# A change to a kernel

A Trainium2 kernel in raw Bass. Each change is traced through the code before it is run; then its result is given, and at the end why.

## The inputs

From the reference program:

~~~python
D_MODEL = 1024
BATCH = 1
SEQ = 512
DEPTH = 2
DEC_BATCH = 8
DEC_SEQ = 1
PAST_LEN = 1024
PAGE_SIZE = 128
N_HEADS = 16
QK_NOPE = 64
QK_ROPE = 32
V_HEAD = 64
Q_LORA = 384
KV_LORA = 256
ROPE_THETA = 10000.0
ATTN_SCALE = (QK_NOPE + QK_ROPE) ** -0.5
Q_BLOCK = 128
POOL_WINDOWS = (2, 4, 8, 16)
N_POOL_GROUPS = len(POOL_WINDOWS)
POOL_GROUP_WIDTH = D_MODEL // N_POOL_GROUPS
POOL_CTX = max(POOL_WINDOWS) - 1
N_EXPERTS = 16
N_EXPERT_GROUPS = 4
EXPERTS_PER_GROUP = N_EXPERTS // N_EXPERT_GROUPS
TOP_K = 2
D_EXPERT = 512
N_MIXERS = 2
N_MLA_LAYERS = (DEPTH + 1) // 2
N_POOL_LAYERS = DEPTH // 2
ALPHA = (2 * DEPTH) ** 0.25
BETA = (8 * DEPTH) ** -0.25
LN_EPS = 1e-5
RMS_EPS = 1e-6
kernel_name = 'mla_pool_hybrid_shared_router_moe_deepnorm_step'
~~~

The reference program's inputs, by name, type and shape:

~~~text
x_prompt: float32 [1, 512, 1024]
x_sample: float32 [8, 1, 1024]
cache_ckv: float32 [1, 80, 128, 256]
cache_krope: float32 [1, 80, 128, 32]
state_pool: float32 [1, 8, 15, 1024]
page_table: int32 [8, 8]
w_dq: float32 [1, 1024, 384]
g_q: float32 [1, 384]
w_uq: float32 [1, 384, 1536]
w_dkv: float32 [1, 1024, 288]
g_kv: float32 [1, 256]
w_uk: float32 [1, 256, 16, 64]
w_uv: float32 [1, 256, 16, 64]
w_o: float32 [1, 1024, 1024]
w_pool: float32 [1, 4, 256, 256]
pool_scale: float32 [1, 1024]
w_router: float32 [1024, 16]
router_bias: float32 [16]
w_gate: float32 [2, 16, 1024, 512]
w_up: float32 [2, 16, 1024, 512]
w_down: float32 [2, 16, 512, 1024]
ln1_g: float32 [2, 1024]
ln1_b: float32 [2, 1024]
ln2_g: float32 [2, 1024]
ln2_b: float32 [2, 1024]
~~~

## The kernel

This version passes the check below. Parts that the changes do not touch are left out, as marked.

~~~python
from contextlib import ExitStack
import numpy as np
import concourse.bass as bass
from concourse import mybir
D = 1024
SEQ = 512
DB = 8
TOK = SEQ + DB
P = 128
NT = SEQ // P + 1
KD = D // P
H, NOPE, ROPE, VH = 16, 64, 32, 64
PAIRS = H // 2
QL, KVL = 384, 256
MQ, MKV = QL // P, KVL // P
# ... lines 16 to 21 stand in the diff
WINDOWS = (2, 4, 8, 16)
ALPHA = 4.0 ** 0.25
SCALE = HQ ** -0.5
LN_EPS, RMS_EPS = 1e-5, 1e-6
BIG = 1e30
HALF = TOK // 2
# ... lines 28 to 36 left out
AXX = mybir.AxisListType.X
def rows_of(i):
    return P if i < NT - 1 else DB
def constants():
    parts, place, at = [], {}, 0
    def put(name, a, *dims):
        nonlocal at
        full = np.zeros((P, int(np.prod(a.shape[1:]))), np.float32)
        full[:a.shape[0]] = a.reshape(a.shape[0], -1)
        parts.append(full)
        place[name] = (at, dims or a.shape[1:])
        at += full.shape[1]
# ... lines 49 to 62 left out
    def natural(t):
        out = np.zeros((P, NT, half), np.float32)
        for j in range(NT):
            out[:rows_of(j), j] = t[P * j:P * j + rows_of(j)]
        return out
# ... lines 68 to 74 stand in the diff
    for g, w in enumerate(WINDOWS):
        for c in range(BAND):
            for r in range(max(0, c - w + 1), min(P, c + 1)):
                band[r, 0, g, c] = 1.0 / min(c + 1, w)
# ... lines 79 to 95 left out
    put("real_row", (i < DB).astype(np.float32)[:, None])
    put("no_row", (i >= DB).astype(np.float32)[:, None])
    put("over_k", rowwise(np.arange(NOV)))
    put("even_k", rowwise(np.arange(0, NOV, 2)))
# ... lines 100 to 105 stand in the diff
    with ctx:
        def sem(name):
            return ctx.enter_context(nc.semaphore(name))
        def sb(name, shape, dt=F32):
            return ctx.enter_context(nc.sbuf_tensor(name, shape, dt))
# ... lines 111 to 117 stand in the diff
        arena = sb("arena", [P, 15152])
        PS = ctx.enter_context(nc.psum_tensor("PS", [P, 4096], F32))
        def view(buf, off, *dims):
            n = int(np.prod(dims))
            ap = buf[:, off:off + n]
            if len(dims) == 2:
                return ap.rearrange("p (a b) -> p a b", a=dims[0])
            if len(dims) == 3:
                return ap.rearrange("p (a b c) -> p a b c", a=dims[0], b=dims[1])
            return ap
        def const(name):
            off, dims = place[name]
# ... lines 130 to 133 left out
        def bank(b, *dims, off=0):
            return view(PS, 512 * b + off, *(dims or (512,)))
        ident, ones, before = const("ident"), const("ones"), const("before")
        rope_q, cos_k, sin_k = const("rope_q"), const("cos_k"), const("sin_k")
        causal, own_sample = const("causal"), const("own_sample")
        band, band_s, own_s = const("band"), const("band_s"), const("own_s")
        slot0, slot_over, steps = const("slot0"), const("slot_over"), const("steps")
        before_e, earlier, prefer = const("before_e"), const("earlier"), const("prefer")
# ... lines 142 to 147 left out
        R0, R1 = ring
# ... lines 149 to 161 left out
        probT = view(R1, 2048, 2, 512)
        wqn = view(R1, 6936, MQ, 2 * HQ)
        wuq = view(R1, 7512, MQ, 256)
        wuk = view(R1, 8280, MKV, P)
# ... lines 166 to 185 stand in the diff
        qr = view(arena, 14936, DB, H)
        xe = [view(arena, 768 * s, CAP // 32, D // 4) for s in range(2)]
        xeT = [view(arena, 2048 + 768 * s, KD, CAP) for s in range(2)]
        sg = [view(arena, 3584 + 384 * s, KF, CAP) for s in range(2)]
# ... lines 190 to 224 left out
        rsum = view(small, 44, 8)
        rinv = view(small, 52, 8)
        s_mneg, s_sum, s_inv = view(small, 60, 1), view(small, 61, 1), view(small, 62, 1)
        bn = view(small, 66, NT, 12)
# ... lines 229 to 236 stand in the diff
        ZSTEP = -(-(TILES + 2) // (PAIRS - 2))
        xs = nc.dram_tensor("expert_rows", (ZSTEP * (PAIRS - 2) * CAP, D), F32).ap()
        yd = nc.dram_tensor("expert_out", (TILES * CAP, D), F32).ap()
        c_ld, wdq_ld, wdkv_ld, gain_ld, wuv_ld, router_ld, wo_ld = (
            sem(n) for n in ("c_ld", "wdq_ld", "wdkv_ld", "gain_ld", "wuv_ld", "router_ld", "wo_ld"))
        x_ld = [sem(f"x_ld{i}") for i in range(NT)]
# ... lines 243 to 249 stand in the diff
        latent_st = sem("latent_st")
        passed = sem("passed")
        pool_out = sem("pool_out")
        xt_ps = sem("xt_ps")
        xt_ev = [sem("xt_ev_dve"), sem("xt_ev_act")]
        cq_ps, cq_copied, cq_squared, cq_sum, rq_std, cq_done = (
            sem(n) for n in ("cq_ps", "cq_copied", "cq_squared", "cq_sum", "rq_std", "cq_done"))
        kraw_zero, kv_ps, kv_ss, kv_std, kv_ready, kr_ready, ck_ps, ck_ev = (
            sem(n) for n in ("kraw_zero", "kv_ps", "kv_ss", "kv_std", "kv_ready", "kr_ready",
                             "ck_ps", "ck_ev"))
        dve_step = sem("dve_step")
        wq_even, wq_odd, q_ps, q_ev, for_act, act_ev = (
            sem(n) for n in ("wq_even", "wq_odd", "q_ps", "q_ev", "for_act", "act_ev"))
        s_ps, min_set, exp_set, t_ps, o_ps, rinv_set, o_ev = (
            sem(n) for n in ("s_ps", "min_set", "exp_set", "t_ps", "o_ps", "rinv_set", "o_ev"))
        pt_ev = [sem("pt_ev_dve"), sem("pt_ev_act")]
        ql_ps, qb_set, tp_ps, sc_ps, new_masked, smin_set, sexp_set, sinv_set = (
            sem(n) for n in ("ql_ps", "qb_set", "tp_ps", "sc_ps", "new_masked", "smin_set",
                             "sexp_set", "sinv_set"))
        tp_ev = [sem("tp_ev_dve"), sem("tp_ev_act")]
        spT_ps, spT_ev, pv_ps, onat_set, ol_ps, ol_ev, uv_ps, uv_ev = (
            sem(n) for n in ("spT_ps", "spT_ev", "pv_ps", "onat_set", "ol_ps", "ol_ev", "uv_ps", "uv_ev"))
        mix_ps = sem("mix_ps")
        ln_z, ln_out = ([sem(f"{n}_{L}") for L in range(2)] for n in ("ln_z", "ln_out"))
        ln_agg, ln_std, ln_rstd, ln_nrm, ln_gam = (sem(n) for n in ("ln_agg", "ln_std", "ln_rstd", "ln_nrm", "ln_gam"))
        turn_ps, turn_ev = sem("turn_ps"), sem("turn_ev")
        lg_zero, lg_ps, lg_exp, sel_set, cnt_ps, idx_set, tab_set, scat, xscaled = (
            sem(n) for n in ("lg_zero", "lg_ps", "lg_exp", "sel_set", "cnt_ps", "idx_set", "tab_set",
                             "scat", "xscaled"))
        gath = [sem(f"gath{s}") for s in range(3)]
        diag_set, sum_ps, last_gath3, last_gath4 = (sem(n) for n in ("diag_set", "sum_ps", "last_gath3", "last_gath4"))
        last_gath, last_rows = gath + [last_gath3, last_gath4], (96, 96, 64, 32, 32)
        def expert_sems(L):
            two = ("wg_ld", "wu_ld", "wd_ld", "xe_ld", "y_st", "gate_ps", "up_ps", "down_ps")
            one = ("xeT_set", "sg_set", "h_set", "yT_set", "back_ps", "y_set")
            return {n: [sem(f"{n}{s}_{L}") for s in range(2)] for n in two} | {n: sem(f"{n}_{L}") for n in one}
        S = [expert_sems(0), expert_sems(1)]
# ... lines 287 to 290 left out
        page_bank = [4, 5, 3]
# ... lines 292 to 295 left out
        def hold(eng, s, value):
            eng.wait_ge(s, value)
            if not isinstance(value, int):
                eng.sem_inc(passed, 1)
        @block.sync
        def _(sp):
            sp.dma_start(C[:, 0:P], t["consts"][:, 0:P]).then_inc(x_ld[0], 16)
            for i in range(4):
# ... lines 304 to 310 stand in the diff
            sp.dma_start(gkv, bcast(t["g_kv"][0])).then_inc(gain_ld, 16)
            sp.dma_start(page_ids[0:1, :], t["page_table"].rearrange("b n -> (b n)").unsqueeze(0)).then_inc(pt_ld, 16)
            def load_pair(j):
                sp.dma_start(wqn, t["w_uq"][0].rearrange("(m p) n -> p m n", p=P)[:, :, bass.ds(2 * HQ * j, 2 * HQ)]
# ... lines 315 to 319 left out
            sp.dma_start(wr[:, :, :], t["w_router"].rearrange("(k p) n -> p k n", p=P)).then_inc(router_ld, 16)
# ... lines 321 to 328 left out
            for i in range(4):
                sp.dma_start(t["o_ckv_p"][0, 0, P * i:P * (i + 1), :], ckv[:, i, :]).then_inc(latent_st, 16)
                sp.dma_start(t["o_kr_p"][0, 0, P * i:P * (i + 1), :], krot[:, i, :]).then_inc(latent_st, 16)
            sp.dma_start(t["o_ckv_s"][0, :, 0, :], ckv[0:DB, 4, :]).then_inc(latent_st, 16)
            sp.dma_start(t["o_kr_s"][0, :, 0, :], krot[0:DB, 4, :]).then_inc(latent_st, 16)
            sp.dma_start(t["o_pool_s"][0, :, 0:CTX - 1, :], t["state_pool"][0, :, 1:CTX, :]).then_inc(out_st, 16)
# ... lines 335 to 348 stand in the diff
                sp.wait_ge(wq_odd, j)
                sp.wait_ge(for_act, 4 * j - 2)
                load_pair(j)
                sp.dma_start(xs[bass.ds(ZSTEP * CAP * (j - 2), ZSTEP * CAP), :].rearrange("(a p) d -> p a d", p=CAP),
# ... lines 353 to 364 stand in the diff
                    sp.wait_ge(*gate_free)
                sp.dma_start(wg[s], t["w_gate"][L, bass.ds(e, 1), :, :].rearrange("a (p k) f -> p (a k) f", p=P)
                             ).then_inc(q["wg_ld"][s], 16)
                if up_free:
                    sp.wait_ge(*up_free)
                sp.dma_start(wu[s], t["w_up"][L, bass.ds(e, 1), :, :].rearrange("a (p k) f -> p (a k) f", p=P)
                             ).then_inc(q["wu_ld"][s], 16)
                if down_free:
                    sp.wait_ge(*down_free)
                sp.dma_start(wd[s], t["w_down"][L, bass.ds(e, 1), :, :].rearrange("a (k p) d -> p (a k) d", p=P)
                             ).then_inc(q["wd_ld"][s], 16)
# ... lines 376 to 382 stand in the diff
                    sp.wait_ge(S[0]["xe_ld"][1], 64 * (nh + 1))
                    sp.dma_start(pscale, bcast(t["pool_scale"][0])).then_inc(st_ld, 16)
                    sp.dma_start(state[0:DB * CTX, :], t["state_pool"][0].rearrange("b c d -> (b c) d")).then_inc(st_ld, 16)
                    for slot, rows in ((0, 64), (1, 64), (2, 32)):
                        sp.wait_ge(gath[slot], rows)
# ... lines 388 to 406 left out
        def _(pe):
# ... lines 408 to 511 left out
            def attend(p, odd, par, meanwhile):
                def turned(i):
# ... lines 514 to 570 left out
            def latent_q():
                pe.wait_ge(ln_z[0], 4)
                for j in range(PAIRS):
                    for c in range(MKV):
                        for at in (0, 64):
# ... lines 576 to 643 stand in the diff
                            last = nc.tensor.matmul(bank(3, PAIRS, DB, 2, off=256)[at:at + 64, j, :, :],
                                                    wuv[:, c, P * j + at:P * j + at + 64], olat[:, c, :, 2 * j:2 * j + 2],
                                                    start=(c == 0), stop=(c == MKV - 1))
# ... lines 647 to 698 left out
            def router(L, i):
# ... lines 700 to 703 left out
                pe.wait_ge(turn_ev, turns[0])
                if i == 0:
                    pe.wait_ge(lg_zero, L + 1)
# ... lines 707 to 713 stand in the diff
            def counts(L):
                pe.wait_ge(sel_set, L + 1)
                nc.tensor.matmul(bank(6, NT * E, off=128), before, r_sel, start=True, stop=True)
                last = nc.tensor.matmul(bank(6, NT * E, off=208), ones, r_sel, start=True, stop=True)
                last.then_inc(cnt_ps, 1)
            def experts(L):
# ... lines 720 to 767 left out
                nh = pe.value_load(n_half[0:1, 0:1], min_val=E // 2, max_val=TILES // 2)
                with pe.Fori(0, nh) as u:
                    for s in range(2):
                        tile(u, s)
# ... lines 772 to 787 stand in the diff
            mix(0, 4)
            router(0, 4)
            counts(0)
# ... lines 791 to 830 left out
        def _(pool_e):
# ... lines 832 to 844 left out
            with pool_e.Fori(1, PAIRS) as j:
                hold(pool_e, wqn_ld, 16 * (j + 1))
                hold(pool_e, q_ps, 4 * j - 2)
# ... lines 848 to 861 stand in the diff
                    hold(pool_e, gb_ld[L][1], 32)
# ... lines 863 to 875 stand in the diff
                q = S[L]
                hold(pool_e, idx_set, 2 * (L + 1))
                hold(pool_e, zero_st, 16 * (PAIRS - 1))
                hold(pool_e, ln_out[L], NT)
                for i in range(NT):
                    for idx in (idx_a, idx_b):
                        pool_e.indirect_dma_start(
                            xs[:, :], bass.IndirectOffsetOnAxis(ap=idx[0:rows_of(i), i:i + 1], axis=0),
                            X[0:rows_of(i), i, :], None).then_inc(scat, 16)
                hold(pool_e, scat, 160 * (L + 1))
                if L == 0:
                    hold(pool_e, q["xeT_set"], 1)
                    pool_e.dma_start(gb[:, 0, :], bcast(t["ln1_g"][1])).then_inc(gb_ld[1][0], 16)
                    pool_e.dma_start(gb[:, 1, :], bcast(t["ln1_b"][1])).then_inc(gb_ld[1][0], 16)
# ... lines 890 to 893 left out
                def gather(i):
# ... lines 895 to 897 left out
                    for idx, y in ((idx_a, ya), (idx_b, yb)):
                        pool_e.indirect_dma_start(y[s][0:n, :], None, yd[:, :],
                                                  bass.IndirectOffsetOnAxis(ap=idx[0:n, i:i + 1], axis=0)).then_inc(gath[s], 16)
# ... lines 901 to 925 left out
        def _(act):
# ... lines 927 to 931 left out
            for n in range(2 * MQ):
                act.wait_ge(cq_copied, n + 1)
                part = (slice(None), n // 2, slice(HALF * (n % 2), HALF * (n % 2 + 1)))
                nc.scalar.activation(sq[part], cq[part], ACT.Square).then_inc(cq_squared, 1)
            act.wait_ge(c_ld, 16)
            for i in range(NT):
# ... lines 938 to 945 left out
                if i == 0:
                    for hf in range(2):
                        act.wait_ge(cq_sum, hf + 1)
                        nc.scalar.activation(rq[:, HALF * hf:HALF * (hf + 1)], bank(hf, HALF), ACT.Sqrt, scale=1.0 / QL,
                                             bias=rms_eps).then_inc(rq_std, 1)
# ... lines 951 to 963 left out
            def exps(p, par):
                for i in (3, 2, 1, 0):
                    act.wait_ge(min_set, 8 * p + 4 * par + scored(i))
                    c = 4 * par + i
                    nc.scalar.activation(prob[:, i, 0:P * (i + 1)], score(i), ACT.Exp, scale=-1.0,
                                         bias=mneg[:, c:c + 1], accum_out=rsum[:, c:c + 1]).then_inc(exp_set, 1)
            def take_probs(p, par, i):
                act.wait_ge(t_ps, 8 * p + 4 * par + 4 - i)
                nc.scalar.activation(probT[:, 1, 0:P * (i + 1)], bank(6, P * (i + 1)), ACT.Copy).then_inc(pt_ev[1], 1)
            def take_heads(p, n):
                act.wait_ge(for_act, n)
                nc.scalar.activation(oT[:, bass.ds(p, 1), 0:SEQ], bank(7, 1, SEQ), ACT.Copy).then_inc(act_ev, 1)
# ... lines 976 to 1000 left out
            def take_turn(dst, src_dims, cols=None):
                n = turns[0]
                turns[0] += 1
                act.wait_ge(turn_ps, n + 1)
                src = bank(turn_bank[n % 3], *src_dims)
                nc.scalar.activation(dst, src if cols is None else src[:, :, 0:cols], ACT.Copy).then_inc(turn_ev, 1)
            def deviation(L, which, k, i=None):
# ... lines 1008 to 1010 left out
                nc.scalar.activation(std[0:n, i:i + 1], mv[0:n, i, 1:2], ACT.Sqrt, bias=ln_eps[0:n, :]).then_inc(ln_std, 1)
            def normalise(L, i):
                n = rows_of(i)
                deviation(L, 1, i)
                act.wait_ge(ln_rstd, i + 1)
                nc.scalar.activation(X[0:n, i, :], X[0:n, i, :], ACT.Identity, scale=rstd[0:n, i:i + 1],
# ... lines 1017 to 1023 stand in the diff
                    for c in range(4):
                        act.dma_start(xe[s][32 * c:32 * (c + 1), :, :],
                                         xs[first, 256 * c:256 * (c + 1)].rearrange("(a j) d -> j a d", j=32)
                                         ).then_inc(q["xe_ld"][s], 16)
                act.wait_ge(lg_ps, L + 1)
                nc.scalar.activation(r_exp, bank(6, NT * E), ACT.Exp, scale=-1.0).then_inc(lg_exp, 1)
                act.wait_ge(tab_set, 2 * L + 2)
                nh = act.value_load(n_half[0:1, 0:1], min_val=E // 2, max_val=TILES // 2)
                act.sem_inc(q["y_set"], 1)
                for s in range(2):
                    act.sem_inc(q["y_st"][s], 16)
# ... lines 1035 to 1037 left out
                for i in range(NT):
                    n = rows_of(i)
                    nc.scalar.activation(X[0:n, i, :], X[0:n, i, :], ACT.Copy, scale=ALPHA).then_inc(xscaled, 1)
                def store(tl, s, count):
                    act.wait_ge(q["back_ps"], tl + 2)
                    act.wait_ge(q["y_st"][s], count)
                    nc.scalar.activation(ys[s][0:CAP, 0:512], bank(4)[0:CAP, :], ACT.Copy).then_inc(q["y_set"], 1)
                    act.wait_ge(q["y_set"], 2 * tl + 4)
                    act.dma_start(yd[bass.ds(CAP * tl, CAP), :], ys[s][0:CAP, :]).then_inc(q["y_st"][s], 16)
                def tile(u, s, more):
# ... lines 1048 to 1055 left out
                    nc.scalar.activation(yT[:, 0:4, :], bank(4, 4, CAP), ACT.Copy).then_inc(q["yT_set"], 1)
                tile(0, 0, False)
                tile(0, 1, True)
                with act.Fori(1, nh) as u:
# ... lines 1060 to 1091 stand in the diff
            deviation(0, 0, 4)
            take_rows(0, 4)
            experts(0)
            for step in range(2 * NT + 1):
# ... lines 1096 to 1114 left out
        def _(dve):
            chain = [0]
            def link(ins):
                chain[0] += 1
                ins.then_inc(dve_step, 1)
                dve.wait_ge(dve_step, chain[0])
            def mark(ins):
                chain[0] += 1
                ins.then_inc(dve_step, 1)
# ... lines 1124 to 1130 left out
            for i in range(NT):
                dve.wait_ge(xt_ps, 2 * i + 1)
                v.tensor_copy(XT[:, 0:4, P * i:P * i + rows_of(i)], bank((2 * i) % 4, 4, P)[:, :, 0:rows_of(i)]).then_inc(xt_ev[0], 1)
# ... lines 1134 to 1138 left out
            for i in range(NT):
# ... lines 1140 to 1147 left out
                if i >= 1 and i <= MQ:
                    m = i - 1
                    ins = v.scalar_tensor_tensor(out=cq[:, m, :], in0=cq[:, m, :], scalar=gq[:, m:m + 1], in1=rq,
# ... lines 1151 to 1166 left out
            v.tensor_copy(kT[1][0:64, :], ckT[0:64, 2, 0:SEQ]).then_inc(kr_ready, 1)
            def take_q(j, parity, hf, n):
# ... lines 1169 to 1172 left out
                ins = v.tensor_tensor(qT[parity][:, HALF * hf:HALF * (hf + 1)], ps, tab, ALU.mult)
                if hf:
# ... lines 1175 to 1178 left out
                    ins = v.tensor_tensor(qr[hi, :, bass.ds(2 * j + parity, 1)], ps[hi, c].unsqueeze(2),
                                          tab[hi, c].unsqueeze(2), ALU.mult)
                ins.then_inc(q_ev, 1)
# ... lines 1182 to 1192 left out
            def head_out(p, par):
                dve.wait_ge(exp_set, 8 * p + 4 * par + 4)
                v.reciprocal(rinv[:, 4 * par:4 * par + 4], rsum[:, 4 * par:4 * par + 4]).then_inc(rinv_set, 1)
                dve.wait_ge(rinv_set, 2 * p + par + 1)
                dve.wait_ge(o_ps, 2 * p + par + 1)
                v.tensor_tensor(osb[:, :, VH * par:VH * (par + 1)], bank(3, 4, VH, off=256 * par),
                                rinv[:, 4 * par:4 * par + 4].unsqueeze(2).to_broadcast([P, 4, VH]), ALU.mult).then_inc(o_ev, 1)
# ... lines 1200 to 1206 left out
                    head_out(p, par)
            for par in range(2):
                for hf in range(2):
                    take_q(0, par, hf, 2 * par + hf + 1)
# ... lines 1211 to 1260 stand in the diff
                    ins = v.tensor_copy(oT[part, :, SEQ:TOK].unsqueeze(3), bank(3, PAIRS, DB, 2, off=256)[part, :, :, e:e + 1])
                ins.then_inc(uv_ev, 1)
            def stats(L, which, i):
# ... lines 1264 to 1266 left out
                if which == 0:
                    dve.wait_ge(mix_ps, NT * L + i + 1)
                    if i < NT - 1:
                        v.scalar_tensor_tensor(out=x, in0=x, scalar=ALPHA, in1=view(PS, 1024 * (i % 2), D)[0:n, :],
                                               op0=ALU.mult, op1=ALU.add).then_inc(ln_z[L], 1)
                    else:
                        for g in range(4):
                            part = X[0:n, i, 256 * g:256 * (g + 1)]
                            ins = v.scalar_tensor_tensor(out=part, in0=part, scalar=ALPHA,
                                                         in1=bank(0, 256)[32 * g:32 * g + n, :], op0=ALU.mult, op1=ALU.add)
                        ins.then_inc(ln_z[L], 1)
                else:
# ... lines 1279 to 1283 left out
                    v.scalar_tensor_tensor(out=x, in0=yb[s][0:n, :], scalar=cb[0:n, i:i + 1], in1=x,
                                           op0=ALU.mult, op1=ALU.add).then_inc(ln_z[L], 1)
                dve.wait_ge(ln_z[L], k)
                for c in range(2):
                    ins = v.bn_stats(bn[0:n, i, 6 * c:6 * c + 6], X[0:n, i, 512 * c:512 * (c + 1)])
# ... lines 1289 to 1466 left out
            for i in range(NT - 1):
                v.tensor_scalar(diag[:, i, 0, :], ident, ca[:, i:i + 1], None, ALU.mult)
                ins = v.tensor_scalar(diag[:, i, 1, :], ident, cb[:, i:i + 1], None, ALU.mult)
            ins.then_inc(diag_set, 1)
            experts(1)
            def last_norm(k, i, halves):
                n = rows_of(i)
                x = X[0:n, i, :]
                for c in range(2):
                    ins = v.bn_stats(bn[0:n, i, 6 * c:6 * c + 6], halves[c])
# ... lines 1477 to 1479 left out
                src = x if i == 4 else view(PS, 512 * sum_at[i], D)
# ... lines 1481 to 1503 left out
def kernel(**inputs):
# ... lines 1505 to 1507 left out
    consts, place = constants()
# ... lines 1509 to 1518 left out
~~~

## The check

Each version is built for the chip and then run in the instruction-level simulator with its race detector on. The run must end, and the outputs must be finite and agree with the reference within bounds. A version can fail by a data race, a semaphore race, a deadlock, NaN or inf, wrong values, a read of memory that it has not written, or a refusal by the build. The simulator fills memory that was never written with NaN and refuses most reads of bytes that still belong to an earlier tile. The race detector takes semaphore waits and drains, with what follows from them, as order. Queue order serves between TensorE's matmuls and transposes, except in the row-tile case below; on another engine it does not order a compute instruction's write after an earlier compute instruction's read, whatever the distance. It also counts as data races, when nothing orders them, two engines on one PSUM bank and 32-partition quadrant, reads included; two matmuls from different row tiles of one tiling mode into one bank and quadrant; and two Pool instructions in which different Q7 cores both read or both write the same 16 partitions, the cores being counted from each operand's start partition. A wait on an engine's compute instruction covers its earlier compute instructions. Most reads of SBUF or PSUM bytes last written under another tensor's name are refused, padding included.

## Change 1, to the kernel above

~~~diff
--- before.py
+++ after.py
@@ -16,6 +16,8 @@
 HQ = NOPE + ROPE
 PAGE, NPAGES, NPHYS = 128, 8, 80
 PAST = PAGE * NPAGES
+BATCHES = DB // 2
+LATE = P + 64
 E, GROUPS, EPG, F = 16, 4, 4, 512
 KF = F // P
 CTX = 15
@@ -68,7 +70,11 @@
     put("cos_k", natural(cos))
     put("sin_k", natural(sin))
     put("causal", np.concatenate([np.zeros((P, SEQ - P)), np.where(i[None, :] > i[:, None], BIG, 0.0)], 1))
-    put("own_sample", np.broadcast_to(np.where(np.eye(DB) > 0, 0.0, BIG)[None], (H, DB, DB)))
+    own = np.full((P, BATCHES, DB), BIG)
+    for u in range(BATCHES):
+        for ab in range(2):
+            own[32 * ab:32 * ab + 32, u, 2 * u + ab] = 0.0
+    put("own_sample", own)
     band = np.zeros((P, 2, 4, BAND), np.float32)
     band_s = np.zeros((DB * CTX, 4, DB), np.float32)
     own_s = np.zeros((DB, 4, DB), np.float32)
@@ -100,6 +106,8 @@
     put("expert", rowwise(e))
     put("ln_eps", np.full((P, 1), LN_EPS))
     put("rms_eps", np.full((P, 1), RMS_EPS))
+    put("fold4", (i[:, None] % 32 == i[None, :] % 32))
+    put("fold2", (i[:, None] % 64 == np.arange(64)[None, :]))
     return np.concatenate(parts, 1).astype(np.float32), place
 def build(nc, t, consts_shape, place):
     ctx = ExitStack()
@@ -111,7 +119,8 @@
         ring = [sb("ring0", [P, 12288]), sb("ring1", [P, 12288])]
         X = sb("X", [P, NT, D])
         gb = sb("gb", [P, 4, D])
-        C = sb("C", list(consts_shape))
+        held = consts_shape[1] - LATE
+        C = sb("C", [P, held])
         wr = sb("wr", [P, KD, E])
         small = sb("small", [P, 272])
         ids = sb("ids", [P, 128], I32)
@@ -166,20 +175,24 @@
         qT = [view(R1, 8536, TOK), view(R1, 9056, TOK)]
         kT = [view(R1, 9576, SEQ), view(R1, 10088, SEQ)]
         osb = view(R1, 10600, 4, P)
-        ckp = [view(R1, at, NPAGES, KVL) for at in (3072, 0, 6144)]
-        krp = [view(R1, at, NPAGES, 4, ROPE) for at in (5120, 2048, 8192)]
-        kpT = view(R1, 9216, 3, PAST)
+        ckp = [[view(R1, 4096 * slot + 2048 * ab, NPAGES, KVL) for ab in range(2)] for slot in range(3)]
+        krp = view(R0, 10240, DB, 2, P)
         zero_src = view(R1, 11264, D)
         oT = view(arena, 0, PAIRS, TOK)
         ckv = view(arena, 4160, NT, KVL)
         ckT = view(arena, 5440, 3, TOK)
         XT = view(arena, 7168, KD, TOK)
-        xr = [[view(R0, 8192 + 1024 * s, KD, P) for s in range(2)], [view(arena, 7168 + 1024 * s, KD, P) for s in range(2)]]
+        xr = [[view(R1, 8192 + 1024 * (i % 2), KD, P) for i in range(NT - 1)] + [view(R0, 8192, KD, P)],
+              [view(arena, 7168 + 1024 * (i % 2), KD, P) for i in range(NT)]]
         wukT = view(arena, 7168, PAIRS, KVL)
         qlat = view(arena, 9216, MKV, DB, H)
         olat = view(arena, 9472, MKV, DB, H)
-        ps_s = view(arena, 9728, PAST + DB)
-        psT_s = view(arena, 10760, NPAGES + 1, H)
+        kpT = [[view(arena, 7168 + 1024 * c, PAST) for c in range(MKV)], [view(R0, 8192 + 1024 * c, PAST) for c in range(MKV)]]
+        krT = [view(C, place["rope_q"][0] + 256 * ab, 2, P) for ab in range(2)]
+        ps_s = view(arena, 9728, 512 + DB)
+        psT_s = view(arena, 10248, 4, P)
+        psT_new = view(arena, 10760, P)
+        qb = [view(arena, 10888 + 192 * a, 3, 2, 32) for a in range(2)]
         wuv = view(arena, 11328, MKV, D)
         cq = view(arena, 13376, MQ, TOK)
         qs = view(arena, 7000, PAIRS, 16)
@@ -229,8 +242,10 @@
         mv = view(small, 126, NT, 2)
         std, rstd, nmr = view(small, 136, NT), view(small, 141, NT), view(small, 146, NT)
         ca, cb = view(small, 152, NT), view(small, 158, NT)
-        qb = [view(arena, 10904 + 48 * s, 3, H) for s in range(3)]
         onat = view(arena, 13376, KVL)
+        qz = view(arena, 13632, DB, 4, 32)
+        fold4, fold2 = view(arena, 14656, P), view(arena, 14656 + P, 64)
+        s_min, s_other, s_total = view(small, 63, 1), view(small, 64, 1), view(small, 65, 1)
         page_ids = ids[:, 0:64]
         idx_a, idx_b = ids[:, 64:69], ids[:, 72:77]
         tile_ids, n_half = ids[:, 80:112], ids[:, 120:121]
@@ -243,7 +258,7 @@
         pt_ld, wqn_ld, wuk_ld, zero_set, zero_st = (
             sem(n) for n in ("pt_ld", "wqn_ld", "wuk_ld", "zero_set", "zero_st"))
         page_ld = [sem(f"page_ld{s}") for s in range(3)]
-        kr_ld, kr_dup = sem("kr_ld"), sem("kr_dup")
+        kr_ld, fold_ld = sem("kr_ld"), sem("fold_ld")
         gb_ld = [[sem(f"gb{w + 1}_ld_{L}") for w in range(2)] for L in range(2)]
         wp_ld, st_ld, wp_ready = sem("wp_ld"), sem("st_ld"), sem("wp_ready")
         out_st = sem("out_st")
@@ -304,7 +319,7 @@
                 sp.dma_start(X[:, i, :], t["x_prompt"][0, P * i:P * (i + 1), :]).then_inc(x_ld[i], 16)
             sp.dma_start(X[0:DB, 4, :], t["x_sample"][:, 0, :]).then_inc(x_ld[4], 16)
             sp.dma_start(wdq, t["w_dq"][0].rearrange("(k p) n -> p k n", p=P)).then_inc(wdq_ld, 16)
-            sp.dma_start(C[:, P:], t["consts"][:, P:]).then_inc(c_ld, 16)
+            sp.dma_start(C[:, P:], t["consts"][:, P:held]).then_inc(c_ld, 16)
             with nc.allow_non_contiguous_dma(reason="384 words"):
                 sp.dma_start(gq, t["g_q"][0].rearrange("(m p) -> p m", p=P)).then_inc(gain_ld, 16)
             sp.dma_start(wdkv, t["w_dkv"][0].rearrange("(k p) n -> p k n", p=P)).then_inc(wdkv_ld, 16)
@@ -335,14 +350,15 @@
             sp.wait_ge(wq_odd, 1)
             sp.wait_ge(for_act, 3)
             load_pair(1)
-            def load_pages(b, s):
-                for n in range(NPAGES):
-                    page = sp.value_load(page_ids[0:1, bass.ds(b * NPAGES + n, 1)], min_val=0, max_val=NPHYS - 1)
-                    sp.dma_start(ckp[s][:, n, :], t["cache_ckv"][0, bass.ds(page, 1), :, :].rearrange("a p d -> (a p) d")
-                                 ).then_inc(page_ld[s], 16)
+            def load_pages(u):
+                for ab in range(2):
+                    for n in range(NPAGES):
+                        at = (2 * u + ab) * NPAGES + n
+                        page = sp.value_load(page_ids[0:1, at:at + 1], min_val=0, max_val=NPHYS - 1)
+                        sp.dma_start(ckp[u % 3][ab][:, n, :],
+                                     t["cache_ckv"][0, bass.ds(page, 1), :, :].rearrange("a p d -> (a p) d")
+                                     ).then_inc(page_ld[u % 3], 16)
             sp.wait_ge(pt_ld, 16)
-            sp.wait_ge(cq_sum, 2)
-            load_pages(0, 0)
             sp.wait_ge(zero_set, 1)
             zeros = zero_src[0:CAP, :].unsqueeze(1)
             with sp.Fori(2, PAIRS) as j:
@@ -353,12 +369,15 @@
                              zeros.to_broadcast([CAP, ZSTEP, D])).then_inc(zero_st, 16)
             sp.dma_start(yd[E * CAP:, :].rearrange("(a p) d -> p a d", p=CAP), zeros.to_broadcast([CAP, NOV, D])
                          ).then_inc(zero_st, 16)
-            with sp.Fori(0, (DB - 2) // 3) as u:
-                for d in (1, 2, 3):
-                    sp.wait_ge(pv_ps, 3 * u + d)
-                    load_pages(3 * u + d, d % 3)
-            sp.wait_ge(pv_ps, DB - 1)
-            load_pages(DB - 1, 1)
+            sp.wait_ge(pv_ps, 1)
+            load_pages(0)
+            sp.dma_start(view(arena, 14656, LATE), t["consts"][:, held:]).then_inc(fold_ld, 16)
+            load_pages(1)
+            sp.wait_ge(zero_st, 16 * (PAIRS - 1))
+            sp.wait_ge(sc_ps, 1)
+            load_pages(2)
+            sp.wait_ge(pv_ps, 2)
+            load_pages(3)
             def load_expert(L, e, s, gate_free=None, up_free=None, down_free=None):
                 q = S[L]
                 if gate_free:
@@ -376,7 +395,7 @@
             for L in range(2):
                 q = S[L]
                 if L == 0:
-                    load_expert(0, 0, 1, gate_free=(pv_ps, DB + 2))
+                    load_expert(0, 0, 1, gate_free=(pv_ps, BATCHES + 1))
                     load_expert(0, 1, 0, gate_free=(mix_ps, NT), down_free=(lg_ps, 1))
                 else:
                     sp.wait_ge(S[0]["xeT_set"], 2 * nh + 1)
@@ -576,68 +595,78 @@
                             last = nc.tensor.matmul(bank(3, MKV, PAIRS, 16)[at:at + 64, c, j, :],
                                                     wukT[:, j, P * c + at:P * c + at + 64], qs[:, j, :], start=True, stop=True)
                 last.then_inc(ql_ps, 1)
-            def turn_pages(b, s, use):
-                pe.wait_ge(page_ld[s], 16 * NPAGES * use)
-                n = 0
+            def fold_rope():
+                pe.wait_ge(fold_ld, 16)
+                nc.tensor.matmul(bank(2, P), fold4, qr.rearrange("p b h -> p (b h)"), start=True, stop=True
+                                 ).then_inc(ql_ps, 1)
+            def turn_pages(u):
+                pe.wait_ge(page_ld[u % 3], 32 * NPAGES * (u // 3 + 1))
+                for n in range(10):
+                    N = 10 * u + n
+                    if n == 8:
+                        pe.wait_ge(kr_ld, 16 * NPAGES * DB)
+                    if N >= 3:
+                        pe.wait_ge(tp_ev[(N - 3) % 2], (N - 3) // 2 + 1)
+                    elif N == 2:
+                        pe.wait_ge(qb_set, 1)
+                    for a in range(4 if n < 8 else 2):
+                        if n < 8:
+                            ab, c, hf = n // 4, n // 2 % 2, n % 2
+                            src = ckp[u % 3][ab][:, 4 * hf + a, P * c:P * (c + 1)]
+                        else:
+                            src = krp[:, 2 * u + n - 8, a, :]
+                        last = nc.tensor.transpose(bank(page_bank[N % 3], 4, P)[:, a, :], src, ident)
+                    last.then_inc(tp_ps, 1)
+            def score_pages(u):
+                pe.wait_ge(tp_ev[0], 5 * u + 5)
+                pe.wait_ge(tp_ev[1], 5 * u + 5)
+                pe.wait_ge(qb_set, u + 1)
+                for c in range(MKV):
+                    for g in range(4):
+                        nc.tensor.matmul(bank(0)[32 * g:32 * g + 32, :], qb[u % 2][:, c, g % 2, :],
+                                         kpT[g % 2][c][:, 512 * (g // 2):512 * (g // 2 + 1)], start=(c == 0), stop=False)
+                for a in range(4):
+                    for g in range(4):
+                        nc.tensor.matmul(bank(0, 4, P)[32 * g:32 * g + 32, a, :], qz[:, 2 * u + g % 2, a, :],
+                                         krT[g % 2][:, g // 2, :], start=False, stop=(a == 3))
                 for c in range(3):
-                    if c == MKV:
-                        pe.wait_ge(kr_dup, b + 1)
-                    for hf in range(2):
-                        if n >= 3:
-                            pe.wait_ge(tp_ev[(n - 3) % 2], 3 * b + (n - 3) // 2 + 1)
-                        elif n == 2 and isinstance(b, int) and b == 0:
-                            pe.wait_ge(qb_set, 1)
-                        for a in range(4):
-                            pg = 4 * hf + a
-                            src = (ckp[s][:, pg, P * c:P * (c + 1)] if c < MKV
-                                   else krp[s][:, pg, :, :].rearrange("p a b -> p (a b)"))
-                            last = nc.tensor.transpose(bank(page_bank[n % 3], 4, P)[:, a, :], src, ident)
-                        last.then_inc(tp_ps, 1)
-                        n += 1
-            def turn_latent_out(b):
-                hold(pe, onat_set, b + 1)
+                    for g in range(4):
+                        last = nc.tensor.matmul(bank(1, DB)[32 * g:32 * g + 32, :], qb[u % 2][:, c, g % 2, :], ckT[:, c, SEQ:TOK],
+                                                start=(c == 0), stop=(c == 2))
+                last.then_inc(sc_ps, 1)
+            def weigh_pages(u):
+                pe.wait_ge(spT_ev, u + 1)
+                if u:
+                    pe.wait_ge(ol_ev, u)
+                for a in range(4):
+                    for g in range(4):
+                        last = nc.tensor.matmul(bank(7, KVL)[32 * g:32 * g + 32, :], psT_s[:, a, 32 * g:32 * g + 32],
+                                                ckp[u % 3][g % 2][:, 4 * (g // 2) + a, :], start=(a == 0), stop=(a == 3 and g >= 2))
+                for g in range(2):
+                    last = nc.tensor.matmul(bank(7, KVL)[32 * g:32 * g + 32, :], psT_new[0:DB, 32 * g:32 * g + 32], ckv[0:DB, 4, :],
+                                            start=False, stop=True)
+                last.then_inc(pv_ps, 1)
+            def turn_latent_out(u):
+                pe.wait_ge(onat_set, u + 1)
                 for c in range(MKV):
-                    last = nc.tensor.transpose(bank(7, MKV, H, off=256)[:, c, :], onat[0:H, P * c:P * (c + 1)], ident[0:H, 0:H])
+                    last = nc.tensor.matmul(bank(7, MKV, 64, off=256)[:, c, :], onat[:, P * c:P * (c + 1)], fold2, start=True, stop=True)
                 last.then_inc(ol_ps, 1)
-            def sample(b, s, before, after_one, following):
-                pe.wait_ge(tp_ev[0], 3 * b + 3)
-                pe.wait_ge(tp_ev[1], 3 * b + 3)
-                pe.wait_ge(qb_set, b + 1)
-                for hf in range(2):
-                    for c in range(3):
-                        nc.tensor.matmul(bank(hf)[0:H, :], qb[s][:, c, :], kpT[:, c, 512 * hf:512 * (hf + 1)],
-                                         start=(c == 0), stop=(c == 2))
-                for c in range(3):
-                    last = nc.tensor.matmul(bank(2, DB)[0:H, :], qb[s][:, c, :], ckT[:, c, SEQ:TOK], start=(c == 0), stop=(c == 2))
-                last.then_inc(sc_ps, 1)
-                if after_one:
-                    weigh_pages(b - 1, before)
-                if following:
-                    turn_pages(*following)
-                if after_one:
-                    turn_latent_out(b - 1)
-                hold(pe, sexp_set, b + 1)
-                turned = bank(6, NPAGES + 1, H, off=256)
-                for n in range(NPAGES):
-                    nc.tensor.transpose(turned[:, n, :], ps_s[0:H, P * n:P * (n + 1)], ident[0:H, 0:H])
-                nc.tensor.transpose(turned[0:DB, NPAGES, :], ps_s[0:H, PAST:PAST + DB], ident[0:H, 0:H]).then_inc(spT_ps, 1)
-                if after_one:
-                    pe.wait_ge(ol_ev, b)
-            def weigh_pages(b, s):
-                pe.wait_ge(spT_ev, b + 1)
-                for n in range(NPAGES):
-                    nc.tensor.matmul(bank(7, KVL)[0:H, :], psT_s[:, n, :], ckp[s][:, n, :], start=(n == 0), stop=False)
-                nc.tensor.matmul(bank(7, KVL)[0:H, :], psT_s[0:DB, NPAGES, :], ckv[0:DB, 4, :], start=False, stop=True
-                                 ).then_inc(pv_ps, 1)
             def samples():
-                sample(0, 0, None, False, (1, 1, 1))
-                with pe.Fori(0, (DB - 2) // 3) as u:
-                    for d in (1, 2, 3):
-                        sample(3 * u + d, d % 3, (d - 1) % 3, True, (3 * u + d + 1, (d + 1) % 3, u + 1 + (d + 1) // 3))
-                sample(DB - 1, 1, 0, True, None)
-                weigh_pages(DB - 1, 1)
-                turn_latent_out(DB - 1)
-                pe.wait_ge(ol_ev, DB)
+                for u in range(BATCHES):
+                    score_pages(u)
+                    if u:
+                        weigh_pages(u - 1)
+                    if u < BATCHES - 1:
+                        turn_pages(u + 1)
+                    if u:
+                        turn_latent_out(u - 1)
+                    pe.wait_ge(sexp_set, u + 1)
+                    for a in range(4):
+                        nc.tensor.transpose(bank(2, 4, P)[:, a, :], ps_s[:, P * a:P * (a + 1)], ident)
+                    nc.tensor.transpose(bank(6, P, off=256)[0:DB, :], ps_s[:, 512:512 + DB], ident).then_inc(spT_ps, 1)
+                weigh_pages(BATCHES - 1)
+                turn_latent_out(BATCHES - 1)
+                pe.wait_ge(ol_ev, BATCHES)
                 for j in range(PAIRS):
                     for c in range(MKV):
                         for at in (0, 64):
@@ -707,7 +736,7 @@
                 for k in range(KD):
                     for at in range(0, n, 64):
                         m = min(64, n - at)
-                        last = nc.tensor.matmul(bank(6, NT, E)[at:at + m, i, :], xr[L][i % 2][:, k, at:at + m], wr[:, k, :],
+                        last = nc.tensor.matmul(bank(6, NT, E)[at:at + m, i, :], xr[L][i][:, k, at:at + m], wr[:, k, :],
                                                 start=(k == 0), stop=(k == KD - 1))
                 if i == NT - 1:
                     last.then_inc(lg_ps, 1)
@@ -772,16 +801,17 @@
                 turn_back(2 * nh)
             pe.wait_ge(wo_ld, 16)
             pe.wait_ge(act_ev, 4 * PAIRS)
-            pe.sem_inc(pv_ps, 2)
+            pe.sem_inc(pv_ps, 1)
             pe.wait_ge(router_ld, 32)
             mix(0, 0)
             for i in range(1, 4):
                 mix(0, i)
                 router(0, i - 1)
             latent_q()
-            turn_pages(0, 0, 1)
-            pe.wait_ge(tp_ev[0], 3)
-            pe.wait_ge(tp_ev[1], 3)
+            fold_rope()
+            turn_pages(0)
+            pe.wait_ge(tp_ev[0], 5)
+            pe.wait_ge(tp_ev[1], 5)
             router(0, 3)
             samples()
             pe.wait_ge(uv_ev, 1)
@@ -848,14 +878,6 @@
                 copy_even()
                 hold(pool_e, q_ps, 4 * j)
                 copy_odd()
-            def load_keys(b, s):
-                for n in range(NPAGES):
-                    page = pool_e.value_load(page_ids[0:1, bass.ds(b * NPAGES + n, 1)], min_val=0, max_val=NPHYS - 1)
-                    pool_e.dma_start(krp[s][:, n, 0, :], t["cache_krope"][0, bass.ds(page, 1), :, :].rearrange("a p d -> (a p) d")
-                                     ).then_inc(kr_ld, 16)
-                hold(pool_e, kr_ld, 16 * NPAGES * (b + 1))
-                nc.gpsimd.tensor_copy(krp[s][:, :, 1:4, :], krp[s][:, :, 0:1, :].to_broadcast([P, NPAGES, 3, ROPE])
-                                      ).then_inc(kr_dup, 1)
             def shift(L, i):
                 n = rows_of(i)
                 if i == 0:
@@ -863,13 +885,10 @@
                 hold(pool_e, ln_gam, i + 1)
                 nc.gpsimd.tensor_tensor(X[0:n, i, :], X[0:n, i, :], gb[0:n, 3, :], ALU.add).then_inc(ln_out[L], 1)
             hold(pool_e, pt_ld, 16)
-            load_keys(0, 0)
-            with pool_e.Fori(0, (DB - 2) // 3) as u:
-                for d in (1, 2, 3):
-                    hold(pool_e, pv_ps, 3 * u + d)
-                    load_keys(3 * u + d, d % 3)
-            hold(pool_e, pv_ps, DB - 1)
-            load_keys(DB - 1, 1)
+            for at in range(DB * NPAGES):
+                page = pool_e.value_load(page_ids[0:1, at:at + 1], min_val=0, max_val=NPHYS - 1)
+                pool_e.dma_start(krp[:, at // NPAGES, at // 4 % 2, ROPE * (at % 4):ROPE * (at % 4 + 1)],
+                                 t["cache_krope"][0, bass.ds(page, 1), :, :].rearrange("a p d -> (a p) d")).then_inc(kr_ld, 16)
             hold(pool_e, uv_ps, 1)
             pool_e.dma_start(wpool, t["w_pool"][0].rearrange("g (k p) d -> p (g k) d", p=P)).then_inc(wp_ld, 16)
             for L in range(2):
@@ -1017,7 +1036,7 @@
                                      bias=nmr[0:n, i:i + 1]).then_inc(ln_nrm, 1)
             def take_rows(L, i):
                 for g in range(2):
-                    take_turn(xr[L][i % 2][:, 4 * g:4 * g + 4, 0:rows_of(i)], (4, P), rows_of(i))
+                    take_turn(xr[L][i][:, 4 * g:4 * g + 4, 0:rows_of(i)], (4, P), rows_of(i))
             def experts(L):
                 q = S[L]
                 def load_rows(s, first):
@@ -1060,32 +1079,33 @@
                     tile(u, 0, True)
                     tile(u, 1, True)
                 store(2 * nh - 1, 1, 16 * nh)
-            def take_pages(b):
-                for n in (1, 3, 5):
-                    act.wait_ge(tp_ps, 6 * b + n + 1)
-                    nc.scalar.activation(kpT[:, n // 2, 512:1024], bank(page_bank[n % 3]), ACT.Copy).then_inc(tp_ev[1], 1)
-            def take_latent_out(b):
-                act.wait_ge(ol_ps, b + 1)
-                nc.scalar.activation(olat[:, :, bass.ds(b, 1), :], bank(7, MKV, 1, H, off=256), ACT.Copy).then_inc(ol_ev, 1)
-            def sample(b, after_one, more):
-                act.wait_ge(smin_set, b + 1)
-                nc.scalar.activation(ps_s[0:H, :], view(PS, 0, PAST + DB)[0:H, :], ACT.Exp, scale=-1.0,
-                                     bias=s_mneg[0:H, :], accum_out=s_sum[0:H, :]).then_inc(sexp_set, 1)
-                if more:
-                    take_pages(b + 1)
-                if after_one:
-                    take_latent_out(b - 1)
+            def take_pages(u):
+                for n in range(1, 10, 2):
+                    act.wait_ge(tp_ps, 10 * u + n + 1)
+                    if n < 8:
+                        ab, c, hf = n // 4, n // 2 % 2, n % 2
+                        ins = nc.scalar.activation(kpT[ab][c][:, 512 * hf:512 * (hf + 1)], bank(page_bank[(10 * u + n) % 3]), ACT.Copy)
+                    else:
+                        ins = nc.scalar.activation(krT[n - 8], bank(page_bank[(10 * u + n) % 3], 2, P), ACT.Copy)
+                    ins.then_inc(tp_ev[1], 1)
+            def take_latent_out(u):
+                act.wait_ge(ol_ps, u + 1)
+                nc.scalar.activation(olat[:, :, 2 * u:2 * u + 2, :], bank(7, MKV, 2, 32, off=256)[:, :, :, 0:H], ACT.Copy
+                                     ).then_inc(ol_ev, 1)
             def samples():
-                sample(0, False, True)
-                with act.Fori(1, DB - 1) as b:
-                    sample(b, True, True)
-                sample(DB - 1, True, False)
-                take_latent_out(DB - 1)
+                for u in range(BATCHES):
+                    act.wait_ge(smin_set, u + 1)
+                    nc.scalar.activation(ps_s, view(PS, 0, 512 + DB), ACT.Exp, scale=-1.0, bias=s_mneg, accum_out=s_sum
+                                         ).then_inc(sexp_set, 1)
+                    if u < BATCHES - 1:
+                        take_pages(u + 1)
+                    if u:
+                        take_latent_out(u - 1)
+                take_latent_out(BATCHES - 1)
             deviation(0, 0, 0)
             for i in range(1, 4):
                 take_rows(0, i - 1)
                 deviation(0, 0, i)
-            act.wait_ge(zero_st, 16 * (PAIRS - 1))
             take_pages(0)
             take_rows(0, 3)
             samples()
@@ -1211,50 +1231,63 @@
             with dve.Fori(0, PAIRS - 1) as p:
                 pair(p, True)
             pair(PAIRS - 1, False)
-            def set_qb(b, s):
-                v.tensor_copy(qb[s][:, 0:MKV, :].unsqueeze(2), qlat[:, :, bass.ds(b, 1), :])
-                v.tensor_copy(qb[s][:, MKV:MKV + 1, :], qr[:, bass.ds(b, 1), :]).then_inc(qb_set, 1)
-            def take_pages(b):
-                for n in (0, 2, 4):
-                    dve.wait_ge(tp_ps, 6 * b + n + 1)
-                    v.tensor_copy(kpT[:, n // 2, 0:512], bank(page_bank[n % 3])).then_inc(tp_ev[0], 1)
-            def latent_out(b):
-                dve.wait_ge(pv_ps, b + 3)
-                v.tensor_scalar(onat[0:H, :], bank(7, KVL)[0:H, :], s_inv[0:H, :], None, ALU.mult).then_inc(onat_set, 1)
-            def sample(b, after_one, more_in):
-                if more_in is not None:
-                    set_qb(b + 1, more_in)
-                dve.wait_ge(sc_ps, b + 1)
-                v.tensor_tensor(bank(2, 1, DB)[0:H, :, :], bank(2, 1, DB)[0:H, :, :], own_sample[0:H, bass.ds(b, 1), :], ALU.add
-                                ).then_inc(new_masked, 1)
-                dve.wait_ge(new_masked, b + 1)
-                v.tensor_reduce(s_mneg[0:H, :], view(PS, 0, PAST + DB)[0:H, :], AXX, ALU.min).then_inc(smin_set, 1)
-                if after_one:
-                    latent_out(b - 1)
-                if more_in is not None:
-                    take_pages(b + 1)
-                dve.wait_ge(spT_ps, b + 1)
-                turned = bank(6, NPAGES + 1, H, off=256)
-                v.tensor_copy(psT_s[:, 0:NPAGES, :], turned[:, 0:NPAGES, :])
-                v.tensor_copy(psT_s[0:DB, NPAGES, :], turned[0:DB, NPAGES, :]).then_inc(spT_ev, 1)
-                dve.wait_ge(sexp_set, b + 1)
-                v.reciprocal(s_inv[0:H, :], s_sum[0:H, :]).then_inc(sinv_set, 1)
-                dve.wait_ge(sinv_set, b + 1)
+            def set_qb(u):
+                v.tensor_copy(qb[u % 2][:, 0:MKV, :, 0:H], qlat[:, :, 2 * u:2 * u + 2, :])
+                v.tensor_copy(qb[u % 2][:, MKV, :, 0:H], qr[:, 2 * u:2 * u + 2, :]).then_inc(qb_set, 1)
+            def take_pages(u):
+                for n in range(0, 10, 2):
+                    dve.wait_ge(tp_ps, 10 * u + n + 1)
+                    if n < 8:
+                        ab, c, hf = n // 4, n // 2 % 2, n % 2
+                        ins = v.tensor_copy(kpT[ab][c][:, 512 * hf:512 * (hf + 1)], bank(page_bank[(10 * u + n) % 3]))
+                    else:
+                        ins = v.tensor_copy(krT[n - 8], bank(page_bank[(10 * u + n) % 3], 2, P))
+                    ins.then_inc(tp_ev[0], 1)
+            def latent_out(u):
+                dve.wait_ge(pv_ps, u + 2)
+                v.tensor_scalar(onat, bank(7, KVL), s_inv, None, ALU.mult).then_inc(onat_set, 1)
+            def sample_pair(u):
+                first, second = slice(0, 64), slice(64, P)
+                if u < BATCHES - 1:
+                    set_qb(u + 1)
+                dve.wait_ge(sc_ps, u + 1)
+                link(v.tensor_tensor(bank(1, DB), bank(1, DB), own_sample[:, u, :], ALU.add))
+                link(v.tensor_reduce(s_min, view(PS, 0, 512 + DB), AXX, ALU.min))
+                link(v.tensor_copy(s_other[first, :], s_min[second, :]))
+                link(v.tensor_tensor(s_mneg[first, :], s_min[first, :], s_other[first, :], ALU.min))
+                v.tensor_copy(s_mneg[second, :], s_mneg[first, :]).then_inc(smin_set, 1)
+                if u:
+                    latent_out(u - 1)
+                if u < BATCHES - 1:
+                    take_pages(u + 1)
+                dve.wait_ge(spT_ps, u + 1)
+                v.tensor_copy(psT_s, bank(2, 4, P))
+                v.tensor_copy(psT_new[0:DB, :], bank(6, P, off=256)[0:DB, :]).then_inc(spT_ev, 1)
+                dve.wait_ge(sexp_set, u + 1)
+                link(v.tensor_copy(s_other[first, :], s_sum[second, :]))
+                link(v.tensor_tensor(s_total[first, :], s_sum[first, :], s_other[first, :], ALU.add))
+                if u:
+                    dve.wait_ge(onat_set, u)
+                link(v.reciprocal(s_inv[first, :], s_total[first, :]))
+                link(v.tensor_copy(s_inv[second, :], s_inv[first, :]))
             def samples():
+                v.memset(qz, 0.0)
+                v.memset(qb[0], 0.0)
+                link(v.memset(qb[1], 0.0))
                 dve.wait_ge(ql_ps, 1)
                 for c in range(MKV):
                     ins = v.tensor_copy(qlat[:, c, :, :].rearrange("p b (j e) -> p j e b", e=2),
                                         bank(3, MKV, PAIRS, 16)[:, c, :, :].rearrange("p j (e b) -> p j e b", e=2))
                 link(ins)
-                set_qb(0, 0)
-                dve.wait_ge(zero_st, 16 * (PAIRS - 1))
+                dve.wait_ge(ql_ps, 2)
+                for a in range(4):
+                    part = slice(32 * a, 32 * a + 32)
+                    v.tensor_copy(qz[part, :, a, 0:H], bank(2, DB, H)[part, :, :])
+                set_qb(0)
                 take_pages(0)
-                sample(0, False, 1)
-                with dve.Fori(0, (DB - 2) // 3) as u:
-                    for d in (1, 2, 3):
-                        sample(3 * u + d, True, (d + 1) % 3)
-                sample(DB - 1, True, None)
-                latent_out(DB - 1)
+                for u in range(BATCHES):
+                    sample_pair(u)
+                latent_out(BATCHES - 1)
                 dve.wait_ge(uv_ps, 1)
                 for e in range(2):
                     part = slice(64 * e, 64 * e + 64)
~~~

### Trace

Step 1. Hunks in order.
- Constants `BATCHES`=4, `LATE`=192; `own_sample` becomes [128,4,8]; `fold4` (128 wide) and `fold2` (64 wide) are put last.
- `C` shrinks to `held` columns.
- Views: `ckp` three 4096-word slots in R1; `krp` R0 10240; layer 0 `xr` in R1 8192 (R0 8192 for i=4); `kpT` arena 7168 and R0 8192; `krT` over `rope_q` in C; `ps_s`, `psT_s`, `psT_new`, `qb`, `qz`, folds, `s_min`/`s_other`/`s_total`.
- Semaphores: `kr_dup` goes, `fold_ld` comes.
- SP: pages load per pair of samples; fold load; waits on `pv_ps`, `sc_ps`, `zero_st`.
- PE: `fold_rope`, ten page turns per batch, scores in four column groups, weighing, folded output.
- Pool: 64 key loads without holds.
- ACT and DVE: evacuation, softmax over two halves, unrolled loops.

Step 2. Layout. In the arena, `kpT[0]` takes 7168–9215, `qlat` 9216, `olat` 9472–9727, `ps_s` 9728–10247, `psT_s` 10248–10759, `psT_new` 10760–10887, `qb` 10888–11271, `wuv` 11328. Then `onat` 13376–13631, `qz` 13632–14655, folds 14656–14847, `qr` 14936. No live pair overlaps. `kpT[0]` covers `wukT`, last read by `latent_q`; its first write waits `tp_ps` 1, which PE raises afterwards.

Step 3. Do `qz`, `onat` and the folds overwrite live `cq` (13376–14935)? The query matmuls end before DVE finishes `take_q`, and the SP fold load waits `pv_ps` 1, raised after `act_ev` reaches 4*PAIRS. `krT` overwrites `rope_q`, whose printed use is the query step, finished by then. It stays inside tensor C, so no name changes. The width of `rope_q` is in left-out lines; 512 words are needed.

Step 4. R1 slots. `load_pages(0)` and `(1)` fill 0–8191 after attention. Slot 2 covers `zero_src` (11264) and `xr[0]` (8192–10239). Its load waits `zero_st` 112 (six loop trips plus one, 7*16) and `sc_ps` 1. Score 0 follows `router(0, 3)` on PE, so the row buffers are already read. `load_pages(3)` reuses slot 0 after `pv_ps` 2, which is weigh 0. `page_ld[0]` waits are 256 and 512; the second load cannot start before the first wait passes.

Step 5. R0. `krp` is gated only by `pt_ld` and by Pool's place after its pair loop. What occupies R0 10240–12287 during late attention stands in left-out lines, so nothing printed contradicts it. At the other end, `wd` of expert 1 waits `lg_ps` 1, after every read of `krp`, `kpT[1]` and `xr[0][4]`. `load_expert(0, 0, 1)` waits `pv_ps` 5 = 1+4, the last weigh, so R1 is free.

Step 6. Page turns. N=0,1 use banks 4,5; N=2 uses bank 3 after `qb_set` 1, so `qlat` is already copied out. N=3 waits `tp_ev[0]`≥1. N=10 waits `tp_ev[1]`≥4, the evacuation of N=7, the same bank (index 1). N=39 waits `tp_ev[0]`≥19, which is N=36. Each batch has five even and five odd turns, matching `5 * u + 5`. `kpT` and `krT` are rewritten for u+1 only after `sc_ps` u+1 on DVE and `smin_set` u+1 on ACT, both after score u.

Step 7. Algebra. `krp[:, b, half, 32*q]` holds page 4*half+q, so its transpose puts that page on partitions 32q. `fold_rope` sums `qr` over partitions equal mod 32, the same sum that the replicated keys gave. `qz[32a.., b, a]` selects page a and the product lands in columns 128a. Group g holds sample g%2 and half g//2, matching both `kpT[g % 2][c][:, 512 * (g // 2)...` and `ckp[u % 3][g % 2][:, 4 * (g // 2) + a, :]`. The mask leaves only the own token for groups 0 and 1 and BIG for 2 and 3, so the new token counts once.

Step 8. Accumulation bits. Bank 0 starts at c=0 in each quadrant, over 512 columns, and the rope matmuls accumulate with `start=False`. The Trainium skill's PSUM page clears bits per bank and quadrant, so the interleaved g groups are independent. Bank 7 opens at a=0 for each g; groups 0 and 1 continue with the new token. `turn_latent_out` starts in bank 7 at column 256 only after `onat_set`, when the first half has been read.

Step 9. Unwritten bytes? `qz` and both `qb` are memset and linked before the copies fill 0:H, so padding rows score 0, and their minimum and sum stay finite. All 128 rows of banks 0, 1 and 7 are written. `psT_new` is written and read on 0:8 only. Folds are read after `fold_ld` 16.

Step 10. DVE chain. `s_min`, `s_other` and `s_mneg[first]` are each linked before the next use, and two-input operations keep both SBUF inputs at partition 0. Does `s_inv` change under `latent_out(u-1)`? `dve.wait_ge(onat_set, u)` closes it. `onat` is rewritten after `pv_ps` u+2, and PE issues weigh u after turn u-1. ACT's next `s_sum` write waits `smin_set`, behind the linked reads. The copy that reads `s_mneg[first]` is covered by the following links.

Step 11. Banks. Bank 2: the fold is copied out before `qb_set` 1; transposes at u+1 follow weigh u, which waited `spT_ev`. Bank 0 and 1 at u+1 follow `sexp_set` u+1. Bank 6 at column 256 is read before `spT_ev`, and `router(0, 4)` comes after weigh 3. `latent_out(u)` reads bank 7 after `pv_ps` u+2 and before the turn.

Step 12. Cycle? Iteration 1: PE scores, weighs 0 (`spT_ev` 1), turns pages 2 (SP needs only `sc_ps` 1), then waits `onat_set` 1. DVE does `latent_out(0)` before its evacuations, and ACT evacuates before `take_latent_out(0)`, the order PE issues. Weigh 1 needs `ol_ev` 1, given by ACT in iteration 1. The last weigh needs `ol_ev` 3, given by ACT in iteration 3 before its tail. All waits are met.

Step 13. Unrolling gives 64 `value_load` calls on SP and on Pool, against 40 before in the text. Whether registers run short, and whether 64 Pool loads in flight fill the descriptor rings, the Trainium skill does not say for this case. The removed `zero_st` waits on ACT and DVE guarded the old `kpT` over `zero_src`, and that overlap is gone.

Step 14. No printed line leads to a fault. The riskiest new access is slot 2 over `zero_src` and the router rows, closed by `sp.wait_ge(sc_ps, 1)` with the `zero_st` wait. What remains is unseen: the early content of R0 above 10240 and the added register loads. The forecast is that the check passes.

Verdict before the run: it passes the check (chance of passing: 71 in 100).

### Result

The version passed the check.

## Why change 1 passed

A near version failed with a data race:

~~~text
PsumBankConflict: PSUM bank conflict (core 0): DVE READ(PS) and the earlier PE WRITE(PS) both use PSUM bank 3, partitions 0-31, and nothing orders them: the earlier instruction is PE instruction #1086 and engine DVE is only synchronized with PE instructions through #1085.
Prior Instruction I-2261 :  PE Matmult wait:S[fold_ld]>=16 out=[dt.float32@PS_set+1792:[[4096, 128], [1, 128]]] in=[dt.float32@arena_set+14936:[[15152, 128], [1, 128]], dt.float32@arena_set+14656:[[15152, 128], [1, 128]]] start_tensor_calc=True stop_tensor_calc=True tile_size=(128, 128) tile_position=(0, 0)  update:S[ql_ps]++1
[cut]
~~~

From that version to this one (the hunks that bear on the fault; 5 others are left out):

~~~diff
--- before.py
+++ after.py
@@ -598,5 +598,5 @@
             def fold_rope():
                 pe.wait_ge(fold_ld, 16)
-                nc.tensor.matmul(bank(3, P, off=256), fold4, qr.rearrange("p b h -> p (b h)"), start=True, stop=True
+                nc.tensor.matmul(bank(2, P), fold4, qr.rearrange("p b h -> p (b h)"), start=True, stop=True
                                  ).then_inc(ql_ps, 1)
             def turn_pages(u):
@@ -1281,5 +1283,5 @@
                 for a in range(4):
                     part = slice(32 * a, 32 * a + 32)
-                    v.tensor_copy(qz[part, :, a, 0:H], bank(3, DB, H, off=256)[part, :, :])
+                    v.tensor_copy(qz[part, :, a, 0:H], bank(2, DB, H)[part, :, :])
                 set_qb(0)
                 take_pages(0)
~~~

The fold is the weak point. `latent_q` leaves its result in bank 3, and DVE copies it into `qlat` after `dve.wait_ge(ql_ps, 1)`. The fold is the next PE work and waits only `fold_ld`, so nothing holds it behind that copy.

`nc.tensor.matmul(bank(2, P), fold4, ...)` keeps the two apart. Its reader copies `bank(2, DB, H)` into `qz` after `ql_ps` 2. Bank 2 is free by then: `pe.wait_ge(ln_z[0], 4)` in `latent_q` places it after DVE read `view(PS, 1024 * (i % 2), D)` for i = 3. The next writer of bank 3, turn N = 2, waits `qb_set` 1.

The near version wrote `bank(3, P, off=256)`. The message's `PS_set+1792` is 512*3+256, and the fold is PE #1086, while DVE is synchronized only through #1085. The read is not printed in full; it is likely the `qlat` copy. Disjoint columns do not help. The rule, from the message and the Trainium skill's PSUM page, counts bank and 32-partition quadrant, reads included. Queue order on PE says nothing about DVE's reads.

The trace in hindsight. The forecast was right, but the deciding place was closed on one side only. Step 11's "the fold is copied out before `qb_set` 1" covers bank 2 after the fold; no step asked what DVE still reads when the fold writes, or named `ln_z[0]` 4 as freeing bank 2.

Step 12's "SP needs only `sc_ps` 1" is false: SP also waits `zero_st` 112 and, earlier in its queue, `pv_ps` 1. The other counts hold, among them 256 and 512, 19 for N = 39, and 64 loads against 40.

Steps 3 and 5 rested on left-out lines for `rope_q`'s width and use (step 3 calls the use printed, but no printed line shows one), R0's earlier content and `wd`'s place. The pass settles these, and step 13's register and ring doubts, for the build and simulator only; a chip was not run.

To carry over. When a change adds a matmul straight after one whose PSUM result another engine is still copying out, check the new output's bank and quadrant against that pending read, even at other columns, and find the wait that frees the bank chosen.
